# A change to a kernel

A Trainium2 kernel in raw Bass for eight cores. Each change is traced through the code before it is run; then its result is given, and at the end why.

## The inputs

From the reference program:

~~~python
D_MODEL = 1024
BATCH = 8
SEQ = 2048
DEPTH = 2
CHUNK = 64
N_MIXERS = 2
N_LAYERS_A = (DEPTH + 1) // 2
N_LAYERS_B = DEPTH // 2
RMS_EPS = 1e-6
GLA_HEADS = 4
KEY_DIM = D_MODEL // 2
VALUE_DIM = D_MODEL
HEAD_K = KEY_DIM // GLA_HEADS
HEAD_V = VALUE_DIM // GLA_HEADS
GATE_RANK = 16
GATE_NORMALIZER = 16.0
PROJ_A = 2 * KEY_DIM + 2 * VALUE_DIM + GATE_RANK
SPLITS_A = (KEY_DIM, 2 * KEY_DIM, 2 * KEY_DIM + VALUE_DIM, 2 * KEY_DIM + 2 * VALUE_DIM)
CONV_DIM = D_MODEL
CONV_WIDTH = 3
D_FF = 2816
FFN_CONV_WIDTH = 3
kernel_name = 'hybrid_gla_shortconv_convffn_trunk'
def setup_inputs(seed: int = 0) -> dict:
    key = jax.random.key(seed)
    ks = jax.random.split(key, 20)
    nrm = jax.random.normal
    f32 = jnp.float32
    d = D_MODEL
    return {
        'x': nrm(ks[0], (BATCH, SEQ, d), f32),
        'a_norm': 1.0 + 0.05 * nrm(ks[1], (N_LAYERS_A, d), f32),
        'a_w_in': nrm(ks[2], (N_LAYERS_A, d, PROJ_A), f32) * d ** -0.5,
        'a_w_gate_up': nrm(ks[3], (N_LAYERS_A, GATE_RANK, KEY_DIM), f32) * GATE_RANK ** -0.5,
        'a_b_gate': 0.1 * nrm(ks[4], (N_LAYERS_A, KEY_DIM), f32),
        'a_gn': 1.0 + 0.05 * nrm(ks[5], (N_LAYERS_A, VALUE_DIM), f32),
        'a_w_out': nrm(ks[6], (N_LAYERS_A, VALUE_DIM, d), f32) * VALUE_DIM ** -0.5,
        'b_norm': 1.0 + 0.05 * nrm(ks[7], (N_LAYERS_B, d), f32),
        'b_w_in': nrm(ks[8], (N_LAYERS_B, d, 3 * CONV_DIM), f32) * d ** -0.5,
        'b_conv': nrm(ks[9], (N_LAYERS_B, CONV_WIDTH, CONV_DIM), f32) * CONV_WIDTH ** -0.5,
        'b_w_out': nrm(ks[10], (N_LAYERS_B, CONV_DIM, d), f32) * CONV_DIM ** -0.5,
        'f_norm': 1.0 + 0.05 * nrm(ks[11], (DEPTH, d), f32),
        'f_w_up': nrm(ks[12], (DEPTH, d, 2 * D_FF), f32) * d ** -0.5,
        'f_conv': nrm(ks[13], (DEPTH, FFN_CONV_WIDTH, D_FF), f32) * FFN_CONV_WIDTH ** -0.5,
        'f_w_down': nrm(ks[14], (DEPTH, D_FF, d), f32) * D_FF ** -0.5,
        'final_norm': 1.0 + 0.05 * nrm(ks[15], (d,), f32),
    }
~~~

## The kernel

This version passes the check below. Parts that the changes do not touch are left out, as marked.

~~~python
from contextlib import ExitStack
import numpy as np
import concourse.bass as bass
import concourse.mybir as mybir
from concourse.bass_utils import run_bass_kernel_spmd
F32 = mybir.dt.float32
BF16 = mybir.dt.bfloat16
AF = mybir.ActivationFunctionType
ALU = mybir.AluOpType
D = 1024
T = 2048
NCORES = 8
KC = 8
DFF = 2816
NJ = 22
EPS = 1e-6
HEADS = 4
DK = 128
DV = 256
CH = 64
PROJ_A = 3088
NSLOT = 16
VC = {}
_c = 0
for _name, _n in [("a_gn", 8), ("b_conv0", 8), ("b_conv1", 8), ("b_conv2", 8),
                  ("f_conv00", 22), ("f_conv01", 22), ("f_conv02", 22),
                  ("f_conv10", 22), ("f_conv11", 22), ("f_conv12", 22)]:
    VC[_name] = _c
    _c += _n
NV = _c
NCONST = 128 + 128 + 2
GNORM = {"a_norm": 0, "f_norm0": 1, "b_norm": 2, "f_norm1": 3, "final_norm": 4}
NTT = T // 128
class Tok:
    __slots__ = ("sem", "val")
    def __init__(self, sem, val):
        self.sem = sem
        self.val = val
class Buf:
    __slots__ = ("name", "w", "r")
    def __init__(self, name=""):
        self.name = name
        self.w = None
        self.r = {}
class Q:
    def __init__(self, nc, eng, name, is_pe=False):
        self.eng = eng
        self.sem = nc.alloc_semaphore("q_" + name)
        self.n = 0
        self.seen = {}
        self.is_pe = is_pe
        self.name = name
    def wait(self, tok):
        if tok is None:
            return
        if self.seen.get(tok.sem, 0) >= tok.val:
            return
        self.eng.wait_ge(tok.sem, tok.val)
        self.seen[tok.sem] = tok.val
    def deps(self, reads, writes):
        for b in reads:
            self.wait(b.w)
        for b in writes:
            if b.w is not None and not (self.is_pe and b.w.sem is self.sem):
                self.wait(b.w)
            for s, t in b.r.items():
                if s is self.sem:
                    continue
                self.wait(t)
    def done(self, ins, reads, writes):
        self.n += 1
        ins.then_inc(self.sem, 1)
        tok = Tok(self.sem, self.n)
        for b in reads:
            b.r[self.sem] = tok
        for b in writes:
            b.w = tok
            b.r = {}
        return tok
    def op(self, reads, writes, fn):
        self.deps(reads, writes)
        return self.done(fn(), reads, writes)
class DmaQ:
    def __init__(self, nc, eng, name, nsem):
        self.eng = eng
        self.sems = [nc.alloc_semaphore("d_%s%d" % (name, i)) for i in range(nsem)]
        self.cnt = [0] * nsem
        self.i = 0
        self.seen = {}
    def wait(self, tok):
        if tok is None:
            return
        if self.seen.get(tok.sem, 0) >= tok.val:
            return
        self.eng.wait_ge(tok.sem, tok.val)
        self.seen[tok.sem] = tok.val
    def dma(self, out, in_, reads, writes, extra_waits=()):
# ... lines 98 to 101 left out
        for b in writes:
            self.wait(b.w)
            for t in b.r.values():
                self.wait(t)
        k = self.i % len(self.sems)
        self.i += 1
        self.cnt[k] += 16
# ... lines 109 to 118 left out
    def __init__(self, ap, buf, slots):
        self.ap = ap
        self.buf = buf
        self.slots = slots
class Ring:
    def __init__(self, nc, dq, nslot):
        self.nc = nc
        self.dq = dq
        self.nslot = nslot
        self.t = nc.alloc_sbuf_tensor("wring", [128, nslot * 1024], BF16)
        self.bufs = [Buf("ring%d" % i) for i in range(nslot)]
        self.head = 0
    def align(self):
        half = self.nslot // 2
        if self.head % half:
            self.head = (self.head // half + 1) * half
        if self.head >= self.nslot:
            self.head = 0
    def load(self, src, nparts, shape_free):
        nel = int(np.prod(shape_free))
        ns = (nel + 1023) // 1024
        assert ns <= self.nslot
        if self.head + ns > self.nslot:
            self.head = 0
        s0 = self.head
        self.head += ns
        slots = self.bufs[s0:s0 + ns]
        flat = self.t[0:nparts, s0 * 1024: s0 * 1024 + nel]
        if len(shape_free) == 2:
            dst = flat.rearrange("p (a b) -> p a b", b=shape_free[1])
        else:
            dst = flat
        self.dq.dma(dst, src, [], slots)
        return WBlock(dst, slots, slots)
class Prog:
    def __init__(self):
        nc = bass.Bass("TRN2", target_bir_lowering=False)
        self.nc = nc
        dt = nc.dram_tensor
        self.x = dt("x", [T, D], F32, kind="ExternalInput").ap()
        self.vecs_d = dt("vecs", [128, NV], F32, kind="ExternalInput").ap()
        self.consts_d = dt("consts", [128, NCONST], F32, kind="ExternalInput").ap()
        self.gam_d = dt("gam", [5, D], F32, kind="ExternalInput").ap()
        self.a_w_in = dt("a_w_in", [D, PROJ_A], F32, kind="ExternalInput").ap()
        self.a_wgu = dt("a_wgu", [17, 512], F32, kind="ExternalInput").ap()
        self.a_w_out = dt("a_w_out", [D, D], F32, kind="ExternalInput").ap()
        self.b_w_in = dt("b_w_in", [D, 3 * D], F32, kind="ExternalInput").ap()
        self.b_w_out = dt("b_w_out", [D, D], F32, kind="ExternalInput").ap()
        self.f_w_up = dt("f_w_up", [2, D, 2 * DFF], F32, kind="ExternalInput").ap()
        self.f_w_down = dt("f_w_down", [2, DFF, D], F32, kind="ExternalInput").ap()
        self.out = dt("out", [T, D], F32, kind="ExternalOutput").ap()
        self.pe = Q(nc, nc.tensor, "pe", is_pe=True)
        self.act = Q(nc, nc.scalar, "act")
        self.dve = Q(nc, nc.vector, "dve")
        self.gp = Q(nc, nc.gpsimd, "gp")
        self.sp = DmaQ(nc, nc.sync, "sp", 24)
        self.spo = DmaQ(nc, nc.sync, "spo", NTT)
        self.pool = DmaQ(nc, nc.gpsimd, "pool", NSLOT)
        self.ring = Ring(nc, self.pool, NSLOT)
        self.X = nc.alloc_sbuf_tensor("X", [128, NTT, D], F32)
        self.bX = [[Buf("X%d_%d" % (i, n)) for n in range(2)] for i in range(NTT)]
        self.vecs = nc.alloc_sbuf_tensor("vecs_sb", [128, NV], F32)
        self.consts = nc.alloc_sbuf_tensor("consts_sb", [128, NCONST], F32)
        self.identb = nc.alloc_sbuf_tensor("identb", [128, 128], BF16)
        self.onesV = nc.alloc_sbuf_tensor("onesV", [128, 128], BF16)
        self.bconst = Buf("const")
        self.cst = nc.alloc_sbuf_tensor("cst", [128, 2], F32)
        self.GB = [nc.alloc_sbuf_tensor("gamma%d" % i, [128, D], F32) for i in range(2)]
        self.bGB = [Buf("gb0"), Buf("gb1")]
        self.SS = nc.alloc_sbuf_tensor("ss", [128, 2], F32)
        self.RST = nc.alloc_sbuf_tensor("rst", [128, 2], F32)
        self.SQJ = nc.alloc_sbuf_tensor("sqj", [128, D], BF16)
        self.XTM = [nc.alloc_sbuf_tensor("xtm%d" % i, [128, D], BF16) for i in range(2)]
        self.bSS = [Buf("ss0"), Buf("ss1")]
        self.bRST = [Buf("rst0"), Buf("rst1")]
        self.bSQJ = Buf("sqj")
        self.bXTM = [Buf("xtm0"), Buf("xtm1")]
        self.nnorm = 0
        self.PS = nc.alloc_psum_tensor("PS", [128, 8, 512], F32)
        self.bPS = [Buf("ps%d" % i) for i in range(8)]
        self.bank_age = list(range(8))
        self.bank_clock = 8
        self.bank_set = tuple(range(8))
        self.ident = self.consts[:, 0:128]
        self.M1 = self.consts[:, 128:256]
        self.M2 = self.consts[:, 256:258]
        self.build()
    def sbt(self, name, shape, dtype):
        self._uid = self._uid + 1
        return self.nc.sbuf_tensor("%s_u%d" % (name, self._uid), shape, dtype)
    _uid = 0
    def bank(self, n=1):
        best = min(self.bank_set[::n], key=lambda b: max(self.bank_age[b:b + n]))
        for b in range(best, best + n):
            self.bank_age[b] = self.bank_clock
            self.bank_clock += 1
        return best
    def vcol(self, name, j=0):
        c = VC[name] + j
        return self.vecs[:, c:c + 1]
    def barrier(self):
        qs = [self.pe, self.act, self.dve]
        for q in qs:
            for p in qs + [self.gp]:
                if p is not q and p.n > 0:
                    q.wait(Tok(p.sem, p.n))
    def evac_alt(self, idx):
        return self.act if idx % 2 == 0 else self.dve
    def copy_on(self, q, out, in_, reads, writes):
        if q is self.act:
            return q.op(reads, writes, lambda: self.nc.scalar.copy(out, in_))
        return q.op(reads, writes, lambda: self.nc.vector.tensor_copy(out, in_))
    def load_gamma(self, name):
        g = GNORM[name] % 2
        self.sp.dma(self.GB[g][:], self.gam_d[GNORM[name]:GNORM[name] + 1, :].to_broadcast([128, D]),
                    [], [self.bGB[g]])
    def build(self):
        nc = self.nc
        xv = self.x.rearrange("(i p) d -> i p d", p=128)
        self.sp.dma(self.consts[:], self.consts_d, [], [self.bconst])
        self.sp.dma(self.vecs[:], self.vecs_d, [], [self.bconst])
        self.load_gamma("a_norm")
        for i in range(NTT):
            self.sp.dma(self.X[:, i, :], xv[i], [], self.bX[i])
        self.load_gamma("f_norm0")
        self.dve.op([], [self.bconst], lambda: nc.vector.memset(self.onesV[:], 1.0 / DV))
        self.dve.op([], [self.bconst], lambda: nc.vector.memset(self.cst[:, 0:1], EPS))
        self.dve.op([], [self.bconst], lambda: nc.vector.memset(self.cst[:, 1:2], 1.0))
        self.dve.op([self.bconst], [self.bconst], lambda: nc.vector.tensor_copy(self.identb[:], self.ident))
        self.gla()
        with ExitStack() as eso:
            self.XN = eso.enter_context(self.sbt("xn_shared", [128, KC, T], BF16))
            self.bXN = [Buf("xn") for _ in range(NTT)]
            self.out_toks = []
            for i in range(NTT):
                self.norm_tile("f_norm0", i, self.XN, self.bXN, i)
            self.load_gamma("b_norm")
            self.ffn(0, lambda i: self.norm_tile("b_norm", i, self.XN, self.bXN, i))
            self.load_gamma("f_norm1")
            self.sconv(lambda i: self.norm_tile("f_norm1", i, self.XN, self.bXN, i))
            self.load_gamma("final_norm")
            self.ffn(1, self.final_tile)
            for t in self.out_toks:
                self.sp.wait(t)
            for t in self.out_toks[-1:]:
                self.pe.wait(t)
    def rstd_tile(self, i):
        nc = self.nc
        s = self.nnorm % 2
        self.nnorm += 1
        self.act.op(self.bX[i], [self.bSQJ, self.bSS[s]], lambda: nc.scalar.activation(
            self.SQJ[:], self.X[:, i, :], AF.Square, accum_out=self.SS[:, s:s + 1]))
        self.act.op([self.bSS[s], self.bconst], [self.bRST[s]], lambda: nc.scalar.activation(
            self.RST[:, s:s + 1], self.SS[:, s:s + 1], AF.Ln, bias=self.cst[:, 0:1], scale=1.0 / D))
        self.act.op([self.bRST[s]], [self.bRST[s]], lambda: nc.scalar.activation(
            self.RST[:, s:s + 1], self.RST[:, s:s + 1], AF.Exp, scale=-0.5))
        return s
    def norm_tile(self, gname, i, XN, bXN, t):
        nc = self.nc
        g = GNORM[gname] % 2
        s = self.rstd_tile(i)
        self.dve.op(self.bX[i] + [self.bRST[s], self.bGB[g]], [self.bXTM[s]], lambda: nc.vector.scalar_tensor_tensor(
            self.XTM[s][:], self.X[:, i, :], self.RST[:, s:s + 1], self.GB[g][:], ALU.mult, ALU.mult))
        b = self.bank()
        pt = self.PS[:, b, :].bitcast(BF16).rearrange("p (k t) -> p k t", t=128)
        def tr():
            ins = None
            for kc in range(KC):
                ins = nc.tensor.transpose(pt[:, kc, :], self.XTM[s][:, kc * 128:(kc + 1) * 128], self.identb[:])
            return ins
        self.pe.op([self.bXTM[s], self.bconst], [self.bPS[b]], tr)
        self.copy_on(self.act, XN[:, :, t * 128:(t + 1) * 128], pt, [self.bPS[b]], [bXN[t]])
    def final_tile(self, i):
        nc = self.nc
        g = GNORM["final_norm"] % 2
        s = self.rstd_tile(i)
        ov = self.out.rearrange("(i p) d -> i p d", p=128)
        self.dve.op(self.bX[i] + [self.bRST[s], self.bGB[g]], self.bX[i], lambda: nc.vector.scalar_tensor_tensor(
            self.X[:, i, :], self.X[:, i, :], self.RST[:, s:s + 1], self.GB[g][:], ALU.mult, ALU.mult))
        self.out_toks.append(self.spo.dma(ov[i], self.X[:, i, :], self.bX[i], []))
    def rstd_from_psum(self, out, ps, bps, bout):
        nc = self.nc
        self.act.op(bps + [self.bconst], [bout],
                    lambda: nc.scalar.activation(out, ps, AF.Ln, bias=self.cst[:, 0:1]))
        self.act.op([bout], [bout], lambda: nc.scalar.activation(out, out, AF.Exp, scale=-0.5))
    def proj_tile(self, Y, by, w, nk, i, yi):
        nc = self.nc
        rd = list(by)
        for k in range(nk):
            rd += w[k].buf
        for n in range(2):
            b = self.bank()
            def mmd():
                ins = None
                for k in range(nk):
                    ins = nc.tensor.matmul(self.PS[:, b, :], Y[:, k, yi * 128:(yi + 1) * 128],
                                           w[k].ap[:, n * 512:(n + 1) * 512],
                                           start=(k == 0), stop=(k == nk - 1))
                return ins
            self.pe.op(rd, [self.bPS[b]], mmd)
            xs = self.X[:, i, n * 512:(n + 1) * 512]
            self.dve.op([self.bPS[b], self.bX[i][n]], [self.bX[i][n]],
                        lambda: nc.vector.tensor_tensor(xs, xs, self.PS[:, b, :], ALU.add))
    def ffn(self, l, next_tile):
        nc = self.nc
        groups = [(0, 8), (8, 7), (15, 7)]
        GMAX = 8
        with ExitStack() as es:
            XN = self.XN
            bXN = self.bXN
            H = es.enter_context(self.sbt("ffn_h", [128, GMAX, T], BF16))
            bH = [[Buf("h%d_%d" % (j, t)) for t in range(2)] for j in range(GMAX)]
            Gb = [es.enter_context(self.sbt("ffn_g%d" % i, [128, 2 + 1024], F32)) for i in range(2)]
            A = [es.enter_context(self.sbt("ffn_a%d" % i, [128, 1024], F32)) for i in range(2)]
            HAL = es.enter_context(self.sbt("ffn_hal", [128, 4, 2], F32))
            bHAL = [Buf("hal") for _ in range(4)]
            bG = [Buf("g0"), Buf("g1")]
            bA = [Buf("a0"), Buf("a1")]
            wup = self.f_w_up[l].rearrange("(kc p) c -> p kc c", p=128)
            wdn = self.f_w_down[l].rearrange("(j p) c -> j p c", p=128)
            cw = lambda tap, j: self.vcol("f_conv%d%d" % (l, tap), j)
            unit = 0
            for (g0, gn) in groups:
                jj = 0
                while jj < gn:
                    nb = min(4, gn - jj)
                    j0 = g0 + jj
                    self.ring.align()
                    wg = self.ring.load(wup[:, :, j0 * 128:(j0 + nb) * 128], 128, [KC, nb * 128])
                    wu = self.ring.load(wup[:, :, DFF + j0 * 128:DFF + (j0 + nb) * 128], 128, [KC, nb * 128])
                    for hh in range(2):
                        for jb in range(nb):
                            j = j0 + jb
                            s = unit % 2
                            unit += 1
                            pb = self.bank(2)
                            pu = self.bank(2)
                            def mm(w, bank0):
                                ins = None
                                for kc in range(KC):
                                    for t in range(2):
                                        ins = nc.tensor.matmul(
                                            self.PS[:, bank0 + t, :], w.ap[:, kc, jb * 128:(jb + 1) * 128],
                                            XN[:, kc, (hh * 2 + t) * 512:(hh * 2 + t + 1) * 512],
                                            start=(kc == 0), stop=(kc == KC - 1))
                                return ins
                            rxn = bXN[hh * 8:hh * 8 + 8]
                            psg = self.PS[:, pb:pb + 2, :]
                            psu = self.PS[:, pu:pu + 2, :]
                            bg = [self.bPS[pb], self.bPS[pb + 1]]
                            bu = [self.bPS[pu], self.bPS[pu + 1]]
                            self.pe.op(rxn + wg.buf, bg, lambda: mm(wg, pb))
                            self.pe.op(rxn + wu.buf, bu, lambda: mm(wu, pu))
                            self.act.op(bg, [bA[s]], lambda: nc.scalar.activation(
                                A[s][:], psg, AF.Copy, scale=cw(2, j)))
                            self.act.op(bg, [bG[s]], lambda: nc.scalar.copy(Gb[s][:, 2:2 + 1024], psg))
                            if hh == 0:
                                self.dve.op([], [bG[s]], lambda: nc.vector.memset(Gb[s][:, 0:2], 0.0))
                                self.act.op([bG[s]], [bHAL[jb]], lambda: nc.scalar.copy(
                                    HAL[:, jb, :], Gb[s][:, 1024:1026]))
                            else:
                                self.act.op([bHAL[jb]], [bG[s]], lambda: nc.scalar.copy(
                                    Gb[s][:, 0:2], HAL[:, jb, :]))
                            self.dve.op([bG[s], bA[s]], [bA[s]], lambda: nc.vector.scalar_tensor_tensor(
                                A[s][:], Gb[s][:, 1:1025], cw(1, j), A[s][:], ALU.mult, ALU.add))
                            self.dve.op([bG[s], bA[s]], [bA[s]], lambda: nc.vector.scalar_tensor_tensor(
                                A[s][:], Gb[s][:, 0:1024], cw(0, j), A[s][:], ALU.mult, ALU.add))
                            self.act.op([bA[s]], [bA[s]], lambda: nc.scalar.activation(A[s][:], A[s][:], AF.Silu))
                            self.dve.op([bA[s]] + bu, [bH[jj + jb][hh]], lambda: nc.vector.tensor_tensor(
                                H[:, jj + jb, hh * 1024:(hh + 1) * 1024], A[s][:], psu, ALU.mult))
                    jj += nb
                self.ring.align()
                wd = [self.ring.load(wdn[g0 + k], 128, [D]) for k in range(gn)]
                last = g0 == groups[-1][0]
                for i in range(NTT):
                    self.proj_tile(H, [bH[k][i // 8] for k in range(gn)], wd, gn, i, i)
                    if last and i >= 1:
                        next_tile(i - 1)
                if last:
                    next_tile(NTT - 1)
    def sconv(self, next_tile):
        nc = self.nc
        with ExitStack() as es:
            XN = self.XN
            bXN = self.bXN
            Y = es.enter_context(self.sbt("sc_y", [128, KC, T], BF16))
            bY = [[Buf("y%d_%d" % (j, t)) for t in range(4)] for j in range(KC)]
            Cs = [es.enter_context(self.sbt("sc_c%d" % i, [128, 512], F32)) for i in range(2)]
            Zb = [es.enter_context(self.sbt("sc_z%d" % i, [128, 2 + 512], F32)) for i in range(2)]
            A = [es.enter_context(self.sbt("sc_a%d" % i, [128, 512], F32)) for i in range(2)]
            Bs = [es.enter_context(self.sbt("sc_b%d" % i, [128, 512], F32)) for i in range(2)]
            bB = [Buf("b0"), Buf("b1")]
            bC = [Buf("c0"), Buf("c1")]
            bZ = [Buf("z0"), Buf("z1")]
            bA = [Buf("a0"), Buf("a1")]
            win = self.b_w_in.rearrange("(kc p) c -> p kc c", p=128)
            wout = self.b_w_out.rearrange("(j p) c -> j p c", p=128)
            cw = lambda tap, j: self.vcol("b_conv%d" % tap, j)
            NB = 2
            for j0 in range(0, KC, NB):
                self.ring.align()
                ws = [self.ring.load(win[:, :, sg * D + j0 * 128: sg * D + (j0 + NB) * 128], 128, [KC, NB * 128])
                      for sg in range(3)]
                for jb in range(NB):
                    j = j0 + jb
                    for tt in range(4):
                        s = tt % 2
                        pb = [self.bank() for _ in range(3)]
                        def mm(w, bank):
                            ins = None
                            for kc in range(KC):
                                ins = nc.tensor.matmul(self.PS[:, bank, :], w.ap[:, kc, jb * 128:(jb + 1) * 128],
                                                       XN[:, kc, tt * 512:(tt + 1) * 512],
                                                       start=(kc == 0), stop=(kc == KC - 1))
                            return ins
                        for sg in range(3):
                            self.pe.op(bXN[tt * 4:tt * 4 + 4] + ws[sg].buf, [self.bPS[pb[sg]]],
                                       lambda: mm(ws[sg], pb[sg]))
                        self.act.op([self.bPS[pb[1]]], [bC[s]], lambda: nc.scalar.copy(Cs[s][:], self.PS[:, pb[1], :]))
                        self.act.op([self.bPS[pb[0]]], [bB[s]], lambda: nc.scalar.copy(Bs[s][:], self.PS[:, pb[0], :]))
                        if tt == 0:
                            self.dve.op([], [bZ[s]], lambda: nc.vector.memset(Zb[s][:, 0:2], 0.0))
                        else:
                            self.act.op([bZ[1 - s]], [bZ[s]], lambda: nc.scalar.copy(
                                Zb[s][:, 0:2], Zb[1 - s][:, 512:514]))
                        self.dve.op([bC[s], self.bPS[pb[2]]], [bZ[s]], lambda: nc.vector.tensor_tensor(
                            Zb[s][:, 2:514], Cs[s][:], self.PS[:, pb[2], :], ALU.mult))
                        self.act.op([bZ[s]], [bA[s]], lambda: nc.scalar.activation(
                            A[s][:], Zb[s][:, 2:514], AF.Copy, scale=cw(2, j)))
                        self.dve.op([bZ[s], bA[s]], [bA[s]], lambda: nc.vector.scalar_tensor_tensor(
                            A[s][:], Zb[s][:, 1:513], cw(1, j), A[s][:], ALU.mult, ALU.add))
                        self.dve.op([bZ[s], bA[s]], [bA[s]], lambda: nc.vector.scalar_tensor_tensor(
                            A[s][:], Zb[s][:, 0:512], cw(0, j), A[s][:], ALU.mult, ALU.add))
                        self.dve.op([bA[s], bB[s]], [bY[j][tt]], lambda: nc.vector.tensor_tensor(
                            Y[:, j, tt * 512:(tt + 1) * 512], A[s][:], Bs[s][:], ALU.mult))
            self.ring.align()
            wo = [self.ring.load(wout[kc], 128, [D]) for kc in range(KC)]
            for i in range(NTT):
                self.proj_tile(Y, [bY[k][i // 4] for k in range(KC)], wo, KC, i, i)
                if i >= 1:
                    next_tile(i - 1)
            next_tile(NTT - 1)
    def gla(self):
        nc = self.nc
        PS = self.PS
        bPS = self.bPS
        win = self.a_w_in.rearrange("(kc p) c -> p kc c", p=128)
        wout = self.a_w_out.rearrange("(j p) c -> j p c", p=128)
        nextbank = self.bank
        with ExitStack() as es:
            S = [es.enter_context(self.sbt("gl_s%d" % i, [128, HEADS, DV], F32)) for i in range(2)]
            bS = [[Buf("s") for _ in range(HEADS)] for _ in range(2)]
            WGU = es.enter_context(self.sbt("gl_wgu", [32, 512], BF16))
            bWGU = Buf("wgu")
            self.dve.op([], [bWGU], lambda: nc.vector.memset(WGU[:], 0.0))
            self.pool.dma(WGU[0:17, :], self.a_wgu, [], [bWGU])
            self.dve.op([], bS[1], lambda: nc.vector.memset(S[1][:], 0.0))
            for hf in range(2):
                with ExitStack() as esh:
                    QT = esh.enter_context(self.sbt("gl_qt", [128, HEADS, 1024], BF16))
                    bQT = [[Buf("qt") for _ in range(2)] for _ in range(HEADS)]
                    GL = esh.enter_context(self.sbt("gl_gl", [32, 1024], BF16))
                    bGL = Buf("gl")
                    KD = esh.enter_context(self.sbt("gl_kd", [128, 8, 512], BF16))
                    bKD = [Buf("kd") for _ in range(8)]
                    V = esh.enter_context(self.sbt("gl_v", [128, 8, 1024], BF16))
                    bV = [Buf("v") for _ in range(8)]
                    SR = esh.enter_context(self.sbt("gl_sr", [128, KC, 1024], BF16))
                    bSR = [[Buf("sr") for _ in range(2)] for _ in range(KC)]
                    DEC = esh.enter_context(self.sbt("gl_dec", [128, HEADS, 16], F32))
                    bDEC = [Buf("dec") for _ in range(8)]
                    with ExitStack() as esa:
                        XN = esa.enter_context(self.sbt("gl_xn", [128, KC, 1024], BF16))
                        bXN = [Buf("xn") for _ in range(8)]
                        SPt = [esa.enter_context(self.sbt("gl_sp%d" % i, [128, 512], F32)) for i in range(2)]
                        E = [esa.enter_context(self.sbt("gl_e%d" % i, [128, 512], F32)) for i in range(2)]
                        bSP = [Buf("sp0"), Buf("sp1")]
                        bE = [Buf("e0"), Buf("e1")]
                        for i in range(8):
                            self.norm_tile("a_norm", hf * 8 + i, XN, bXN, i)
                        self.dve.op([], [bGL], lambda: nc.vector.memset(GL[:], 0.0))
                        self.dve.op([], [bGL], lambda: nc.vector.memset(GL[0:17, :], 1.0))
                        self.ring.align()
                        wgl = self.ring.load(win[:, :, 3072:3088], 128, [KC, 16])
                        for tt in range(2):
                            b = nextbank()
                            def mmg():
                                ins = None
                                for kc in range(KC):
                                    ins = nc.tensor.matmul(PS[0:16, b, :], wgl.ap[:, kc, :],
                                                           XN[:, kc, tt * 512:(tt + 1) * 512],
                                                           start=(kc == 0), stop=(kc == KC - 1))
                                return ins
                            self.pe.op(bXN[tt * 4:tt * 4 + 4] + wgl.buf, [bPS[b]], mmg)
                            self.act.op([bPS[b]], [bGL], lambda: nc.scalar.copy(
                                GL[0:16, tt * 512:(tt + 1) * 512], PS[0:16, b, :]))
                        wq = self.ring.load(win[:, :, 0:512], 128, [KC, 512])
                        for j in range(HEADS):
                            for tt in range(2):
                                b = nextbank()
                                def mmq():
                                    ins = None
                                    for kc in range(KC):
                                        ins = nc.tensor.matmul(PS[:, b, :], wq.ap[:, kc, j * 128:(j + 1) * 128],
                                                               XN[:, kc, tt * 512:(tt + 1) * 512],
                                                               start=(kc == 0), stop=(kc == KC - 1))
                                    return ins
                                self.pe.op(bXN[tt * 4:tt * 4 + 4] + wq.buf, [bPS[b]], mmq)
                                self.act.op([bPS[b]], [bQT[j][tt]], lambda: nc.scalar.activation(
                                    QT[:, j, tt * 512:(tt + 1) * 512], PS[:, b, :], AF.Copy, scale=float(DK) ** -0.5))
                        self.ring.align()
                        wk = self.ring.load(win[:, :, 512:1024], 128, [KC, 512])
                        def gate_pre(i):
                            s = i % 2
                            b1 = nextbank()
                            self.pe.op([bGL, bWGU], [bPS[b1]], lambda: nc.tensor.matmul(
                                PS[:, b1, :], GL[:, i * 128:(i + 1) * 128], WGU[:, :], start=True, stop=True))
                            self.act.op([bPS[b1]], [bSP[s]], lambda: nc.scalar.activation(
                                SPt[s][:], PS[:, b1, :], AF.Exp, scale=-1.0))
                            self.act.op([bSP[s], self.bconst], [bSP[s]], lambda: nc.scalar.activation(
                                SPt[s][:], SPt[s][:], AF.Ln, bias=self.cst[:, 1:2]))
                        gate_pre(0)
                        for i in range(8):
# ... lines 542 to 545 left out
                            def mmk():
                                ins = None
                                for kc in range(KC):
                                    ins = nc.tensor.matmul(PS[:, b4, :], XN[:, kc, i * 128:(i + 1) * 128], wk.ap[:, kc, :],
                                                           start=(kc == 0), stop=(kc == KC - 1))
                                return ins
                            self.pe.op([bXN[i]] + wk.buf, [bPS[b4]], mmk)
                            b2 = nextbank()
                            self.pe.op([bSP[s], self.bconst], [bPS[b2]], lambda: nc.tensor.matmul(
                                PS[:, b2, :], self.M1, SPt[s][:], start=True, stop=True))
                            b3 = nextbank()
                            def mmt():
                                ins = None
                                for h in range(HEADS):
                                    ins = nc.tensor.matmul(PS[:, b3, h * 2:h * 2 + 2], SPt[s][:, h * 128:(h + 1) * 128],
                                                           self.M2, start=True, stop=True)
                                return ins
                            self.pe.op([bSP[s], self.bconst], [bPS[b3]], mmt)
                            self.act.op([bPS[b2]], [bE[s]], lambda: nc.scalar.activation(E[s][:], PS[:, b2, :], AF.Exp))
                            self.act.op([bPS[b3]], [bDEC[i]], lambda: nc.scalar.activation(
                                DEC[:, :, 2 * i:2 * i + 2],
                                PS[:, b3, 0:8].rearrange("p (h c) -> p h c", c=2), AF.Exp))
# ... lines 568 to 570 left out
                        for vb in range(2):
                            wv = self.ring.load(win[:, :, 1024 + vb * 512:1024 + (vb + 1) * 512], 128, [KC, 512])
                            for i in range(8):
                                b = nextbank()
                                def mmv():
                                    ins = None
                                    for kc in range(KC):
                                        ins = nc.tensor.matmul(PS[:, b, :], XN[:, kc, i * 128:(i + 1) * 128],
                                                               wv.ap[:, kc, :], start=(kc == 0), stop=(kc == KC - 1))
                                    return ins
                                self.pe.op([bXN[i]] + wv.buf, [bPS[b]], mmv)
                                self.copy_on(self.evac_alt(i), V[:, i, vb * 512:(vb + 1) * 512], PS[:, b, :],
                                             [bPS[b]], [bV[i]])
                        self.ring.align()
                        for rb in range(2):
                            wr = self.ring.load(win[:, :, 2048 + rb * 512:2048 + (rb + 1) * 512], 128, [KC, 512])
                            for jb in range(4):
                                j = rb * 4 + jb
                                for tt in range(2):
                                    b = nextbank()
                                    def mmr():
                                        ins = None
                                        for kc in range(KC):
                                            ins = nc.tensor.matmul(PS[:, b, :], wr.ap[:, kc, jb * 128:(jb + 1) * 128],
                                                                   XN[:, kc, tt * 512:(tt + 1) * 512],
                                                                   start=(kc == 0), stop=(kc == KC - 1))
                                        return ins
                                    self.pe.op(bXN[tt * 4:tt * 4 + 4] + wr.buf, [bPS[b]], mmr)
                                    self.act.op([bPS[b]], [bSR[j][tt]], lambda: nc.scalar.activation(
                                        SR[:, j, tt * 512:(tt + 1) * 512], PS[:, b, :], AF.Silu))
                    self.barrier()
                    with ExitStack() as esb:
                        TQ = 4
                        TW = TQ * CH
                        SB = [esb.enter_context(self.sbt("gl_sb%d" % i, [128, HEADS, DV], BF16)) for i in range(2)]
                        bSB = [Buf("sb0"), Buf("sb1")]
                        OT2 = [esb.enter_context(self.sbt("gl_ot%d" % i, [128, KC, TW], F32)) for i in range(2)]
                        OSQ2 = [esb.enter_context(self.sbt("gl_osq", [128, KC, TW], BF16))] * 2
                        RS = esb.enter_context(self.sbt("gl_rs", [128, HEADS, TW], F32))
                        OF2 = [esb.enter_context(self.sbt("gl_of%d" % i, [128, KC, TW], BF16)) for i in range(2)]
                        bTMP = [Buf("tmp0"), Buf("tmp1")]
                        bOF2 = [[Buf("of") for _ in range(KC)] for _ in range(2)]
# ... lines 613 to 619 left out
                            def mmu():
                                ins = None
                                for h in range(HEADS):
                                    ins = nc.tensor.matmul(
                                        PS[:, su + h // 2, (h % 2) * 256:(h % 2 + 1) * 256],
                                        KD[part:part + 64, i, h * 128:(h + 1) * 128],
                                        V[part:part + 64, i, h * 256:(h + 1) * 256], start=True, stop=True)
                                return ins
                            self.pe.op([bKD[i], bV[i]], [bPS[su], bPS[su + 1]], mmu)
                        def emit_state(c):
                            i = c // 2
                            su = (c % 2) * 2
                            sn = (hf * 16 + c) % 2
                            so = 1 - sn
                            for h in range(HEADS):
                                self.dve.op([bS[so][h], bDEC[i], bPS[su + h // 2]], [bS[sn][h]],
                                            lambda: nc.vector.scalar_tensor_tensor(
                                                S[sn][:, h, :], S[so][:, h, :], DEC[:, h, c:c + 1],
                                                PS[:, su + h // 2, (h % 2) * 256:(h % 2 + 1) * 256],
                                                ALU.mult, ALU.add))
                            self.act.op(bS[sn], [bSB[c % 2]], lambda: nc.scalar.copy(SB[c % 2][:], S[sn][:]))
                        def emit_o(c):
                            tq = c // TQ
                            cl = c % TQ
                            bo = 4 + c % 2
                            def mmo():
                                ins = None
                                for j in range(KC):
                                    h, hv = j // 2, j % 2
                                    ins = nc.tensor.matmul(PS[:, bo, j * 64:(j + 1) * 64],
                                                           SB[c % 2][:, h, hv * 128:(hv + 1) * 128],
                                                           QT[:, h, c * 64:(c + 1) * 64], start=True, stop=True)
                                return ins
                            self.pe.op([bSB[c % 2]] + [bQT[h][c // 8] for h in range(HEADS)], [bPS[bo]], mmo)
                            pso = PS[:, bo, :].rearrange("p (j l) -> p j l", l=64)
                            self.act.op([bPS[bo]], [bOT2[tq % 2][cl]], lambda: nc.scalar.copy(
                                OT2[tq % 2][:, :, cl * 64:(cl + 1) * 64], pso))
                            self.act.op([bPS[bo]], [bOSQ2[tq % 2][cl]], lambda: nc.scalar.activation(
                                OSQ2[tq % 2][:, :, cl * 64:(cl + 1) * 64], pso, AF.Square))
                        def emit_post(tq):
                            ot, osq, of = OT2[tq % 2], OSQ2[tq % 2], OF2[tq % 2]
# ... lines 661 to 663 left out
                                def mmn():
                                    nc.tensor.matmul(PS[:, bn, 0:TW], self.onesV[:], osq[:, 2 * h, :], start=True, stop=False)
                                    return nc.tensor.matmul(PS[:, bn, 0:TW], self.onesV[:], osq[:, 2 * h + 1, :],
                                                            start=False, stop=True)
# ... lines 668 to 677 left out
                            for ti in range(2):
                                def grp(ti=ti):
                                    self.proj_tile(of, bof, wo, KC, hf * 8 + tq * 2 + ti, ti)
                                groups.append(grp)
                            return groups
                        self.bank_set = (6, 7)
# ... lines 684 to 689 left out
                        for c in range(16):
# ... lines 691 to 695 left out
                            if pending and c % 2 == 1:
                                pending.pop(0)()
                            if c % TQ == TQ - 1:
                                while pending:
                                    pending.pop(0)()
                                pending = emit_post(c // TQ)
                        while pending:
                            pending.pop(0)()
                        self.bank_set = tuple(range(8))
                    self.barrier()
def _chunkcols(v):
    v = np.asarray(v, dtype=np.float32)
    return np.ascontiguousarray(v.reshape(-1, 128).T)
def make_consts():
    c = np.zeros((128, NCONST), dtype=np.float32)
    c[:, 0:128] = np.eye(128, dtype=np.float32)
    lp = np.arange(128)[:, None]
    l = np.arange(128)[None, :]
    c[:, 128:256] = np.where((lp > l) & (lp // CH == l // CH), -1.0 / 16.0, 0.0)
    c[:, 256:258] = np.where(lp // CH == np.arange(2)[None, :], -1.0 / 16.0, 0.0)
    return c
def make_in_maps(inp, ncores=NCORES):
    vec = np.zeros((128, NV), dtype=np.float32)
    def put(name, v):
        a = _chunkcols(v)
        vec[:, VC[name]:VC[name] + a.shape[1]] = a
# ... lines 722 to 729 left out
    gam = np.ascontiguousarray(np.stack([np.asarray(v, dtype=np.float32) for v in (
        inp["a_norm"][0], inp["f_norm"][0], inp["b_norm"][0], inp["f_norm"][1], inp["final_norm"])]))
    shared = {
        "gam": gam,
# ... lines 734 to 745 left out
    for c in range(ncores):
        m = dict(shared)
        m["x"] = np.ascontiguousarray(x[c])
        maps.append(m)
    return maps
_PROG_CACHE = {}
def get_prog():
    if "p" not in _PROG_CACHE:
        _PROG_CACHE["p"] = Prog()
    return _PROG_CACHE["p"]
def kernel(**inputs):
    prog = get_prog()
    in_maps = make_in_maps(inputs)
    res = run_bass_kernel_spmd(prog.nc, in_maps, core_ids=list(range(NCORES)))
    return np.stack([np.asarray(r["out"], dtype=np.float32) for r in res.results], axis=0)
~~~

## The check

Each version is built for the chip and then run in the instruction-level simulator with its race detector on. The run must end, and the outputs must be finite and agree with the reference within bounds. A version can fail by a data race, a semaphore race, a deadlock, NaN or inf, wrong values, a read of memory that it has not written, or a refusal by the build. The simulator fills memory that was never written with NaN and refuses most reads of bytes that still belong to an earlier tile.

## Change 1, to the kernel above

~~~diff
--- before.py
+++ after.py
@@ -31,6 +31,7 @@
 NCONST = 128 + 128 + 2
 GNORM = {"a_norm": 0, "f_norm0": 1, "b_norm": 2, "f_norm1": 3, "final_norm": 4}
 NTT = T // 128
+NXTM = 4
 class Tok:
     __slots__ = ("sem", "val")
     def __init__(self, sem, val):
@@ -185,14 +186,13 @@
         self.cst = nc.alloc_sbuf_tensor("cst", [128, 2], F32)
         self.GB = [nc.alloc_sbuf_tensor("gamma%d" % i, [128, D], F32) for i in range(2)]
         self.bGB = [Buf("gb0"), Buf("gb1")]
-        self.SS = nc.alloc_sbuf_tensor("ss", [128, 2], F32)
-        self.RST = nc.alloc_sbuf_tensor("rst", [128, 2], F32)
-        self.SQJ = nc.alloc_sbuf_tensor("sqj", [128, D], BF16)
-        self.XTM = [nc.alloc_sbuf_tensor("xtm%d" % i, [128, D], BF16) for i in range(2)]
-        self.bSS = [Buf("ss0"), Buf("ss1")]
-        self.bRST = [Buf("rst0"), Buf("rst1")]
-        self.bSQJ = Buf("sqj")
-        self.bXTM = [Buf("xtm0"), Buf("xtm1")]
+        self.SS = nc.alloc_sbuf_tensor("ss", [128, NXTM], F32)
+        self.RST = nc.alloc_sbuf_tensor("rst", [128, NXTM], F32)
+        self.XTM = [nc.alloc_sbuf_tensor("xtm%d" % i, [128, D], BF16) for i in range(NXTM)]
+        self.bSS = [Buf("ss") for _ in range(NXTM)]
+        self.bRST = [Buf("rst") for _ in range(NXTM)]
+        self.bXTM = [Buf("xtm") for _ in range(NXTM)]
+        self.turns = []
         self.nnorm = 0
         self.PS = nc.alloc_psum_tensor("PS", [128, 8, 512], F32)
         self.bPS = [Buf("ps%d" % i) for i in range(8)]
@@ -250,24 +250,28 @@
             self.XN = eso.enter_context(self.sbt("xn_shared", [128, KC, T], BF16))
             self.bXN = [Buf("xn") for _ in range(NTT)]
             self.out_toks = []
-            for i in range(NTT):
+            self.norm_tile("f_norm0", 0, self.XN, self.bXN, 0)
+            self.norm_tile("f_norm0", 1, self.XN, self.bXN, 1)
+            for i in range(2, 10):
                 self.norm_tile("f_norm0", i, self.XN, self.bXN, i)
+                self.turn(2)
+            left = [lambda i=i: self.norm_tile("f_norm0", i, self.XN, self.bXN, i) for i in range(10, NTT)]
             self.load_gamma("b_norm")
-            self.ffn(0, lambda i: self.norm_tile("b_norm", i, self.XN, self.bXN, i))
+            self.ffn(0, left, lambda i: self.norm_tile("b_norm", i, self.XN, self.bXN, i))
             self.load_gamma("f_norm1")
             self.sconv(lambda i: self.norm_tile("f_norm1", i, self.XN, self.bXN, i))
             self.load_gamma("final_norm")
-            self.ffn(1, self.final_tile)
+            self.ffn(1, [], self.final_tile)
             for t in self.out_toks:
                 self.sp.wait(t)
             for t in self.out_toks[-1:]:
                 self.pe.wait(t)
     def rstd_tile(self, i):
         nc = self.nc
-        s = self.nnorm % 2
+        s = self.nnorm % NXTM
         self.nnorm += 1
-        self.act.op(self.bX[i], [self.bSQJ, self.bSS[s]], lambda: nc.scalar.activation(
-            self.SQJ[:], self.X[:, i, :], AF.Square, accum_out=self.SS[:, s:s + 1]))
+        self.act.op(self.bX[i], [self.bXTM[s], self.bSS[s]], lambda: nc.scalar.activation(
+            self.XTM[s][:], self.X[:, i, :], AF.Square, accum_out=self.SS[:, s:s + 1]))
         self.act.op([self.bSS[s], self.bconst], [self.bRST[s]], lambda: nc.scalar.activation(
             self.RST[:, s:s + 1], self.SS[:, s:s + 1], AF.Ln, bias=self.cst[:, 0:1], scale=1.0 / D))
         self.act.op([self.bRST[s]], [self.bRST[s]], lambda: nc.scalar.activation(
@@ -276,9 +280,16 @@
     def norm_tile(self, gname, i, XN, bXN, t):
         nc = self.nc
         g = GNORM[gname] % 2
+        assert len(self.turns) < NXTM
         s = self.rstd_tile(i)
         self.dve.op(self.bX[i] + [self.bRST[s], self.bGB[g]], [self.bXTM[s]], lambda: nc.vector.scalar_tensor_tensor(
             self.XTM[s][:], self.X[:, i, :], self.RST[:, s:s + 1], self.GB[g][:], ALU.mult, ALU.mult))
+        self.turns.append((s, XN, bXN, t))
+    def turn(self, keep=0):
+        while len(self.turns) > keep:
+            self.turn_one(*self.turns.pop(0))
+    def turn_one(self, s, XN, bXN, t):
+        nc = self.nc
         b = self.bank()
         pt = self.PS[:, b, :].bitcast(BF16).rearrange("p (k t) -> p k t", t=128)
         def tr():
@@ -319,7 +330,7 @@
             xs = self.X[:, i, n * 512:(n + 1) * 512]
             self.dve.op([self.bPS[b], self.bX[i][n]], [self.bX[i][n]],
                         lambda: nc.vector.tensor_tensor(xs, xs, self.PS[:, b, :], ALU.add))
-    def ffn(self, l, next_tile):
+    def ffn(self, l, left, next_tile):
         nc = self.nc
         groups = [(0, 8), (8, 7), (15, 7)]
         GMAX = 8
@@ -351,6 +362,11 @@
                             j = j0 + jb
                             s = unit % 2
                             unit += 1
+                            if hh == 1:
+                                while left:
+                                    left.pop(0)()
+                                    self.turn(2)
+                                self.turn()
                             pb = self.bank(2)
                             pu = self.bank(2)
                             def mm(w, bank0):
@@ -386,6 +402,12 @@
                             self.act.op([bA[s]], [bA[s]], lambda: nc.scalar.activation(A[s][:], A[s][:], AF.Silu))
                             self.dve.op([bA[s]] + bu, [bH[jj + jb][hh]], lambda: nc.vector.tensor_tensor(
                                 H[:, jj + jb, hh * 1024:(hh + 1) * 1024], A[s][:], psu, ALU.mult))
+                            for _ in range(2):
+                                if left:
+                                    left.pop(0)()
+                                    self.turn(2)
+                            if not left:
+                                self.turn(1 if jb == 0 else 0)
                     jj += nb
                 self.ring.align()
                 wd = [self.ring.load(wdn[g0 + k], 128, [D]) for k in range(gn)]
@@ -394,6 +416,7 @@
                     self.proj_tile(H, [bH[k][i // 8] for k in range(gn)], wd, gn, i, i)
                     if last and i >= 1:
                         next_tile(i - 1)
+                        self.turn(2)
                 if last:
                     next_tile(NTT - 1)
     def sconv(self, next_tile):
@@ -432,8 +455,12 @@
                                                        start=(kc == 0), stop=(kc == KC - 1))
                             return ins
                         for sg in range(3):
+                            if tt == 3:
+                                self.turn()
                             self.pe.op(bXN[tt * 4:tt * 4 + 4] + ws[sg].buf, [self.bPS[pb[sg]]],
                                        lambda: mm(ws[sg], pb[sg]))
+                        if tt >= 1:
+                            self.turn(max(0, len(self.turns) - 2))
                         self.act.op([self.bPS[pb[1]]], [bC[s]], lambda: nc.scalar.copy(Cs[s][:], self.PS[:, pb[1], :]))
                         self.act.op([self.bPS[pb[0]]], [bB[s]], lambda: nc.scalar.copy(Bs[s][:], self.PS[:, pb[0], :]))
                         if tt == 0:
@@ -457,6 +484,7 @@
                 self.proj_tile(Y, [bY[k][i // 4] for k in range(KC)], wo, KC, i, i)
                 if i >= 1:
                     next_tile(i - 1)
+                    self.turn(2)
             next_tile(NTT - 1)
     def gla(self):
         nc = self.nc
@@ -477,8 +505,6 @@
                 with ExitStack() as esh:
                     QT = esh.enter_context(self.sbt("gl_qt", [128, HEADS, 1024], BF16))
                     bQT = [[Buf("qt") for _ in range(2)] for _ in range(HEADS)]
-                    GL = esh.enter_context(self.sbt("gl_gl", [32, 1024], BF16))
-                    bGL = Buf("gl")
                     KD = esh.enter_context(self.sbt("gl_kd", [128, 8, 512], BF16))
                     bKD = [Buf("kd") for _ in range(8)]
                     V = esh.enter_context(self.sbt("gl_v", [128, 8, 1024], BF16))
@@ -492,10 +518,14 @@
                         bXN = [Buf("xn") for _ in range(8)]
                         SPt = [esa.enter_context(self.sbt("gl_sp%d" % i, [128, 512], F32)) for i in range(2)]
                         E = [esa.enter_context(self.sbt("gl_e%d" % i, [128, 512], F32)) for i in range(2)]
+                        GL = esa.enter_context(self.sbt("gl_gl", [32, 1024], BF16))
+                        bGL = Buf("gl")
                         bSP = [Buf("sp0"), Buf("sp1")]
                         bE = [Buf("e0"), Buf("e1")]
                         for i in range(8):
                             self.norm_tile("a_norm", hf * 8 + i, XN, bXN, i)
+                            self.turn(2)
+                        self.turn()
                         self.dve.op([], [bGL], lambda: nc.vector.memset(GL[:], 0.0))
                         self.dve.op([], [bGL], lambda: nc.vector.memset(GL[0:17, :], 1.0))
                         self.ring.align()
~~~

### Trace

1. The diff, in order.
 - `NXTM = 4` is added.
 - `SS` and `RST` widen from 2 to 4 columns. `SQJ` and `bSQJ` go, `XTM` grows to 4 tensors, and `self.turns` appears.
 - `build`: `f_norm0` tiles 0 to 9 are normalised with `turn(2)`. Tiles 10 to 15 become closures in `left`, passed to `ffn(0, ...)`.
 - `rstd_tile`: slot is `nnorm % NXTM`, and the Square output goes to `XTM[s]`.
 - `norm_tile` splits: the transpose, bank and XN copy move to `turn_one`.
 - `ffn`: drains `left` and `turns` before hh==1 units and after every unit. `turn(2)` enters the projection loop.
 - `sconv`: `turn()` at tt==3, partial turns at tt>=1, and `turn(2)` in its projection loop.
 - `gla`: `GL` moves from `esh` to `esa`, and turns surround its norm loop.

2. Space. Resident bytes per partition: X 65536, ring 32768, vecs 656 (NV = 8+24+132 = 164), consts 1032, identb and onesV 512, cst 8, GB 8192, SS and RST 32, XTM 8192. Sum: 116928.
 - FFN: XN 32768, H 32768, Gb 8208, A 8192, HAL 32 give 81968. Total 198896.
 - GLA second phase: S 8192, WGU 1024, QT 8192, KD 8192, V 16384, SR 16384, DEC 256, then SB 4096, OT 16384, OSQ 4096, RS 4096, OF 8192. Total 212416.
 - The Trainium skill's SBUF page puts usable space at about 208 KiB, which is 212992.
 - Before the change the same phase held 114864 + 9216 + 51456 + 36864 = 212400. The growth is 16 bytes, because dropping SQJ (2048) and moving GL (2048) pay for two more XTM tensors (4096). The remaining few hundred bytes cover it, if lines 613 to 619 allocate nothing large; whatever they allocate also fitted before.
 - First phase: 116928 + 9216 + 49408 + 26624 = 202176.

3. XTM slot reuse. Could the Square of a new tile overwrite a slot whose transpose has not been issued? The assert allows at most 3 pending turns, and these are the three latest norms. Norm n uses slot n % 4, whose last user was norm n-4, already turned. The Square declares `[self.bXTM[s], self.bSS[s]]` as writes, so ACT waits for PE's read token in `bXTM[s].r`. The DVE multiply then waits for `bXTM[s].w`, the ACT token. The transpose waits for DVE. Each handover between engines has a wait.

4. SS and RST. Ln waits for Square through `bSS[s].w`, and Exp waits for Ln. The next Ln into `RST` four norms later waits for the DVE reader. The next Square over `SS` follows its own engine's earlier Ln read; ScalarE's queue is strict FIFO, and Exp's wait on `bRST[s].w` has also passed Ln's completion.

5. `f_norm0` order. Norms 0 and 1 leave two pending. Trip i=2 makes three and turns tile 0; i=9 turns tile 7. Pending: 8, 9. In ffn(0), hh=0 reads `bXN[0:8]`, all written. After jb=0: norm 10, turn 8, norm 11, turn 9. The extra turn is skipped because `left` is nonempty. After jb=1: norms 12, 13 and turns 10, 11. After jb=2: norms 14, 15, turns 12, 13, then `turn(0)` gives 14, 15. The first hh=1 unit reads `bXN[8:16]` after all of these, so no unwritten XN is read.

6. Gamma. `load_gamma("b_norm")` is now issued before norms 10 to 15 of `f_norm0`. Does it overwrite their gamma? GNORM is 2 for b_norm, so buffer 0; f_norm0 is 1, so buffer 1. `load_gamma("f_norm1")` takes buffer 1 after ffn(0), when `left` is empty. `final_norm` takes buffer 0 after all b_norm norms have been issued. The printed DMA lines wait for readers of the written Buf.

7. ffn(0) projection. Turns are empty at the start. At i=3, norm 2 makes three pending and tile 0 is turned. At i=15, norm 14 is followed by turn 12. Then norm 15 leaves 13, 14, 15 pending. The copies into XN wait for PE reads through `bXN[t].r`, and every up projection was issued earlier.

8. sconv. First block: tt=0 reads tiles 0 to 3, tt=1 reads 4 to 7, then `turn(1)` turns 13 and 14. At tt=2, tiles 8 to 11 are read, then `turn(0)` turns 15. At tt=3 `self.turn()` finds nothing, and `bXN[12:16]` is complete.
 - Is a bank taken by a turn still unread? At tt=1 `pb` has been filled by matmuls, but its readers are not issued yet. These three banks hold the newest ages; `bank()` takes the minimum, and two turns make five distinct banks of eight. The other banks have their readers issued in earlier iterations or the projection, so the transpose waits on them through `bPS[b].r`. The three held banks are not chosen.

9. sconv to ffn(1). Pending f_norm1 tiles are 13, 14, 15. Unit jb=0, hh=0 reads tiles 0 to 7, then `turn(1)` turns 13 and 14; jb=1 turns 15. The hh=1 units come later. `final_tile` also advances `nnorm` and writes XTM without a turn entry, but turns are empty then. Its DVE write of X waits for ACT's Square through `bX[i]` readers.

10. Banks in ffn. Each unit issues all readers of `pb` and `pu` before its trailing turns. The hh==1 drain comes before `self.bank(2)`. `bank(2)` tests pairs from even starts, and single turns only alter ages. A bad age choice costs a wait.

11. GL. Its readers and writers are the DVE memsets, the copies and `gate_pre`, inside `esa`; lines 542 to 545 are left out but lie inside that scope too. With stacked placement, GL is bytes 24576 to 26624 of the phase region, where RS will lie. RS writes by ACT come after `self.barrier()`, which makes ACT wait for PE's reads of GL. In the second half the DVE memset of GL follows the closing barrier, so ACT's RS writes and PE's reads are complete. Any earlier DVE read of RS is covered too: PE's projection matmuls wait for the later DVE writes of `of`, and DVE waits for PE at the closing barrier. For the new GL Buf, PE waits for the last ACT copy, and ACT had waited for the DVE memsets.

12. gla norm loop. Trips turn tiles 0 to 5 with two kept, and `self.turn()` finishes 6 and 7 before `mmg` reads XN. Turns are empty at each phase change, so no tuple outlives its XN and no turn falls under `bank_set = (6, 7)`.

13. Operands and cycles. Square to BF16 SBUF with an F32 accumulator keeps its former form, and eight BF16 transposes fill 1024 × 2 = 2048 bytes, one bank. Every wait names an already issued instruction, so issue order gives no cycle.

14. Weighing. No fault is found. The riskiest access is the transpose issued in sconv while three filled banks await readers; `best = min(...)` over `bank_age` keeps it off them. The near-full GLA phase is second, with 16 bytes of growth. The forecast is a pass.

Verdict before the run: it passes the check (chance of passing: 91 in 100).

### Result

The version passed the check. It also gave the right result on a Trainium2 chip.

## Why change 1 passed

A near version read memory that it had not written, or went out of bounds:

~~~text
RuntimeError: Attempt to read data for sbuf tensor xn_shared_u42 (id: 62) accessed memory that's potentially conflicting with
  - gl_s0_u1 (line 497, 
~~~

From that version to this one:

~~~diff
--- before.py
+++ after.py
@@ -253,8 +253,8 @@
             self.norm_tile("f_norm0", 0, self.XN, self.bXN, 0)
             self.norm_tile("f_norm0", 1, self.XN, self.bXN, 1)
-            for i in range(2, 9):
+            for i in range(2, 10):
                 self.norm_tile("f_norm0", i, self.XN, self.bXN, i)
                 self.turn(2)
-            left = [lambda i=i: self.norm_tile("f_norm0", i, self.XN, self.bXN, i) for i in range(9, NTT)]
+            left = [lambda i=i: self.norm_tile("f_norm0", i, self.XN, self.bXN, i) for i in range(10, NTT)]
             self.load_gamma("b_norm")
             self.ffn(0, left, lambda i: self.norm_tile("b_norm", i, self.XN, self.bXN, i))
~~~

The rule comes from the code: `Q.deps` waits only on a token already recorded, and `if tok is None: return` lets a read of a Buf with no writer pass. So each XN tile must be turned, in issue order, before the matmul that reads it.

The tightest place is the entry to `ffn(0, ...)`. Its first unit, hh=0, reads `bXN[0:8]`, columns 0 to 1023. Each build trip ends in `self.turn(2)`, so two tiles always stay pending. With `range(2, 10)`, trip i=9 turns tile 7, and tiles 8 and 9 wait. The trailing turns of the hh=0 units fill tiles 8 to 15 before hh=1 reads them.

With `range(2, 9)` the last trip, i=8, turns tile 6. Tile 7 stays pending until after the first unit, whose matmuls read its columns 896 to 1023. The message names a read of `xn_shared_u42` over bytes still belonging to `gl_s0_u1`. That fits if the two tensors start at one address: for kc=0, tile 7 is bytes 1792 to 2047, inside the 4096 bytes of `gl_s0`. The message does not name the reading instruction, so the first-unit matmul is likely.

The trace in hindsight. The forecast was right. Step 5 decided it: "i=9 turns tile 7. Pending: 8, 9", with `bXN[0:8]` written before hh=0; the near version's run confirms that this count is exact. Step 1 is loose: after a unit `ffn` does not drain both lists, it pops at most two closures and may leave up to two tiles pending, as step 5 counts. Step 12 is too wide as worded: "Turns are empty at each phase change". Two tiles (8, 9) are pending on entering ffn(0), and three (13, 14, 15) on entering sconv and again ffn(1), as steps 5, 8 and 9 say; it holds for gla's own changes. Step 14 ranks the sconv banks as riskiest, though the near failure lay in step 5's place. The byte sums of step 2 recount correctly. Steps 2 and 11 leaned on left-out lines for further allocations and for who writes RS; the pass shows that the build fits and that no race was found there, though it does not show who writes RS.

To carry over. When a transpose or copy is deferred with some entries kept pending, count which tile was really issued last before the first consumer, because this kernel's Buf wait passes silently where no writer has been recorded.
